# A change to a kernel

A Trainium2 kernel in Tile. Each change is traced through the code before it is run; then its result is given, and at the end why.

## The inputs

From the reference program:

~~~python
D_MODEL = 1024
BATCH = 1
SEQ = 1024
DEPTH = 1
MIX_WIDTH = D_MODEL
GMLP_WIDTH = MIX_WIDTH // 2
RWKV_WIDTH = MIX_WIDTH - GMLP_WIDTH
HEAD_DIM = 64
GMLP_HEADS = GMLP_WIDTH // HEAD_DIM
RWKV_HEADS = RWKV_WIDTH // HEAD_DIM
CHUNK = 128
DECAY_LORA = 32
ICLR_LORA = 32
GATE_LORA = 96
RWKV_PROJ = 3 * RWKV_WIDTH + DECAY_LORA + ICLR_LORA + GATE_LORA
IN_WIDTH = 2 * GMLP_WIDTH + RWKV_PROJ
N_GROUPS = 4
EXPERTS_PER_GROUP = 8
N_EXPERTS = N_GROUPS * EXPERTS_PER_GROUP
TOP_K = 2
EXPERT_HIDDEN = 512
MOE_BLOCK = 128
RMS_EPS = 1e-6
LN_EPS = 1e-5
GN_EPS = 64e-5
kernel_name = "hybrid_gmlp_rwkv7_hmoe_block"
~~~

The reference program's inputs, by name, type and shape:

~~~text
x: float32 [1, 1024, 1024]
c: float32 [1, 1024]
ada_w: float32 [1, 1024, 6144]
ada_b: float32 [1, 6144]
norm1_g: float32 [1, 1024]
w_in: float32 [1, 1024, 2720]
gmlp_ln_w: float32 [1, 512]
gmlp_ln_b: float32 [1, 512]
gmlp_ws: float32 [1, 8, 128, 128]
gmlp_bs: float32 [1, 8, 128]
rwkv_mu: float32 [1, 1696]
rwkv_w0: float32 [1, 512]
rwkv_w2: float32 [1, 32, 512]
rwkv_a0: float32 [1, 512]
rwkv_a2: float32 [1, 32, 512]
rwkv_g2: float32 [1, 96, 512]
rwkv_k_k: float32 [1, 512]
rwkv_k_a: float32 [1, 512]
rwkv_r_k: float32 [1, 8, 64]
rwkv_gn_w: float32 [1, 512]
rwkv_gn_b: float32 [1, 512]
w_out: float32 [1, 1024, 1024]
norm2_g: float32 [1, 1024]
router_group_w: float32 [1, 1024, 4]
router_group_b: float32 [1, 4]
router_expert_w: float32 [1, 1024, 32]
router_expert_b: float32 [1, 32]
moe_w_gate: float32 [1, 32, 1024, 512]
moe_w_up: float32 [1, 32, 1024, 512]
moe_w_down: float32 [1, 32, 512, 1024]
final_norm_g: float32 [1024]
~~~

## The kernel

This version passes the check below. Parts that the changes do not touch are left out, as marked.

~~~python
import itertools
import math
from contextlib import ExitStack, nullcontext
import concourse.bass as bass
import concourse.tile as tile
from concourse import mybir
from concourse.masks import make_identity
from concourse._compat import with_exitstack
F32 = mybir.dt.float32
F32R = mybir.dt.float32r
I32 = mybir.dt.int32
AF = mybir.ActivationFunctionType
OP = mybir.AluOpType
AX = mybir.AxisListType
PSUM = bass.MemoryType.PSUM
DRAM = bass.MemoryType.DRAM
P = 128
D = 1024
S = 1024
KT = D // P
NT = S // P
GW = 512
HD = 64
C = 64
NC_ = S // C
NEXP = 32
NG = 4
EPG = 8
GATE = 96
FH = 512
# ... lines 31 to 41 stand in the diff
RMS_EPS = 1e-6
LN_EPS = 1e-5
GN_EPS = 64e-5
W_GR, W_SOLVE, W_CH = 1.4, 10.0, 0.7
@with_exitstack
def hybrid_block(ctx, tc, a, out):
    nc = tc.nc
    ctx.enter_context(nc.allow_non_contiguous_dma(reason="column layouts"))
    def mm_(*a_, **k_):
        nc.tensor.matmul(*a_, **k_)
    def tr_(*a_, **k_):
        nc.tensor.transpose(*a_, **k_)
    const = ctx.enter_context(tc.tile_pool(name="const", bufs=1))
    dram = ctx.enter_context(tc.tile_pool(name="dram", bufs=1, space=DRAM))
    psmm = ctx.enter_context(tc.tile_pool(name="psmm", bufs=2, space=PSUM))
    pst = ctx.enter_context(tc.tile_pool(name="pst", bufs=2, space=PSUM))
    psc = ctx.enter_context(tc.tile_pool(name="psc", bufs=3, space=PSUM))
    psy = ctx.enter_context(tc.tile_pool(name="psy", bufs=1, space=PSUM))
# ... lines 60 to 65 stand in the diff
    tabd = dram.tile([NEXP * CAP, 2], I32, name="tabd")
    def mm512():
        return psmm.tile([P, 512], F32, name="mm")
    def c512():
        return psc.tile([P, 512], F32, name="pch")
    def t512():
        return pst.tile([P, 512], F32, name="tt")
    ident = const.tile([P, P], F32, name="ident")
    make_identity(nc, ident)
    ones = const.tile([P, P], F32, name="ones")
    nc.vector.memset(ones, 1.0)
# ... lines 77 to 86 left out
    nc.gpsimd.affine_select(out=up, in_=ones, pattern=[[1, P]], compare_op=OP.is_ge, fill=0.0,
                            base=0, channel_multiplier=-1)
    ups = const.tile([P, P], F32, name="ups")
    nc.gpsimd.affine_select(out=ups, in_=ones, pattern=[[1, P]], compare_op=OP.is_gt, fill=0.0,
                            base=0, channel_multiplier=-1)
    gmask = const.tile([P, P], F32, name="gmask")
    for h in range(2):
        r = slice(h * 64, h * 64 + 64)
# ... lines 95 to 97 left out
    nc.vector.tensor_reduce(hmask, ident.rearrange("p (a b) -> p a b", b=32)[:, :, 16:32], axis=AX.XY, op=OP.add)
    ccol = const.tile([P, 16], F32, name="ccol")
    with tc.tile_pool(name="cr", bufs=1, side="right") as cr:
# ... lines 101 to 103 left out
        pv = t512()
# ... lines 105 to 108 left out
    nrow = sum(n for _, n in VN) + 2
# ... lines 110 to 119 left out
    def rsqrt_small(dst, src, scale, eps, n):
        nc.vector.tensor_scalar(dst, src, scale, eps, op0=OP.mult, op1=OP.add)
        nc.gpsimd.tensor_tensor(dst, dst, nhalf[:, :n], op=OP.pow)
# ... lines 123 to 126 left out
    def small_loads():
        with tc.tile_pool(name="vr", bufs=1) as vr:
# ... lines 129 to 139 left out
            pv = t512()
# ... lines 141 to 145 left out
    def lora_weights():
        with tc.tile_pool(name="lr", bufs=1) as lr:
            for i, nm in enumerate(("rwkv_w2", "rwkv_a2")):
# ... lines 149 to 165 left out
    xp = right.enter_context(tc.tile_pool(name="xp", side="right", bufs=2))
# ... lines 167 to 170 left out
    def ada_section(s, pool, bufs, ahead=2):
        aws = [ada_load(s, k, pool, bufs) for k in range(ahead)]
        yield 0.1
        pm = mm512() if s == 1 else psy.tile([P, 512], F32, name="py")
# ... lines 175 to 198 left out
        two = lambda v: v.rearrange("p (j i) -> p j i", i=2)
# ... lines 200 to 213 left out
        def add(self, src, fn, room=None):
# ... lines 215 to 257 left out
    H, Z, V = {}, {}, {}
# ... lines 259 to 261 left out
    def x_transposes():
        def load(t):
            xt = xp.tile([P, D], F32, name="aw", bufs=2)
            nc.sync.dma_start(xt, xv[4 + t])
            return xt
        xt = load(0)
        yield
        for t in range(4):
# ... lines 270 to 279 left out
            if t < 3:
                xt = load(t + 1)
# ... lines 282 to 355 left out
    def unit_prelude(q):
# ... lines 357 to 364 left out
        for ct in range(4):
# ... lines 366 to 368 left out
            r_, k_, v_ = [Z[hf, ct, i][:, qs] for i in range(3)]
# ... lines 370 to 430 left out
        nc.gpsimd.tensor_tensor(yn, yn, rv.unsqueeze(2).to_broadcast([P, 8, HD]), op=OP.mult)
# ... lines 432 to 458 left out
    def rwkv_unit(q):
# ... lines 460 to 532 left out
        for u in range(32):
            for b, r in enumerate((lo, hi)):
                r16 = slice(r.start, r.start + 16)
                mm_(pt[r, u * 16:(u + 1) * 16], GM[r16, u, 32 * b:32 * b + 32], AY[r16, u, 0:16], start=True, stop=True,
                    skip_group_check=True)
# ... lines 538 to 546 left out
        for u in range(32):
            for b, r in enumerate((lo, hi)):
                r16 = slice(r.start, r.start + 16)
                mm_(pt[r16, u * 16:(u + 1) * 16], Y[r, u, :], GM[r, u, 32 * b + 16:32 * b + 32], start=True, stop=True,
                    skip_group_check=True)
# ... lines 552 to 574 left out
        def evacuate(dst, src, flip=False):
            for i, (s_, eng) in enumerate(halves):
                s_ = halves[1 - i][0] if flip else s_
                if eng is nc.vector:
                    eng.tensor_copy(dst[:, s_], src[:, s_])
                else:
                    eng.activation(dst[:, s_], src[:, s_], AF.Copy)
        X["buf"] = [ec.tile([P, 33, 32], F32, name=f"s{i}").rearrange("p a b -> p (a b)") for i in range(2)]
        pr, one = akv(0)
        for hd in heads:
            one(*hd)
        py = None
        for c in range(4):
# ... lines 588 to 590 left out
            if c % 2 == 0:
                py = psy.tile([P, 512], F32, name="py")
            t0 = (c % 2) * 64
            def out_state(l):
                mm_(py[t0:t0 + 64, l * P:(l + 1) * P], AR[l][:, c, 1, :], S_old[:, l, :], start=(l == 0),
                                 stop=False, skip_group_check=True)
            if not first:
                for l in range(4):
                    mm_(pr[64:128, l * P:(l + 1) * P], AR[l][:, c, 0, :], S_old[:, l, :], start=False, stop=True,
                                     skip_group_check=True)
# ... lines 601 to 604 left out
            if not first:
# ... lines 606 to 608 left out
                if cg < NC_ - 1:
                    for h in range(2):
                        r = slice(64 * h, 64 * h + 64)
                        nc.vector.tensor_tensor(Sdec[r], S_old[r, :, r], PC[r, :, c:c + 1].to_broadcast([64, 4, HD]), op=OP.mult)
            yield W_CH
            pu = c512()
            pr, one = akv(c + 1) if c < 3 else (None, lambda *hd: None)
            for l, h, r, o in heads:
                mm_(pu[64:128, o], GM[64:128, l * 8 + 2 * c + h, 0:64], R[64:128, o], start=True, stop=True)
# ... lines 618 to 620 left out
            if cg < NC_ - 1:
                pS = c512()
                for l, h, r, o in heads:
                    mm_(pS[r, l * HD:(l + 1) * HD], KB[l][:, c, r], VU[:, c, o], start=True, stop=True)
                for h in range(2):
                    r = slice(64 * h, 64 * h + 64)
                    p_ = pS[r, 0:256].rearrange("p (l d) -> p l d", l=4)
                    if first:
                        nc.vector.tensor_copy(S_new[r, :, r], p_)
                    else:
                        nc.vector.tensor_tensor(S_new[r, :, r], Sdec[r], p_, op=OP.add)
            for l, h, r, o in heads:
                mm_(py[t0:t0 + 64, o], GM[:, l * 8 + 2 * c + h, 64:128], VU[:, c, o],
                                 start=(first and l + h == 0), stop=True, skip_group_check=True)
            if c % 2:
                bg.append(group_norm(q, X, py, c // 2))
                next(bg[-1])
            yield W_CH
    O = {}
    TS = 32 * max(CAPS)
    tabT = const.tile([64, TS], F32, name="tabT")
    slotno = const.tile([P, TS], F32, name="slotno")
    Mall = const.tile([P, NT, 2, NEXP], F32, name="Mall")
    rks = const.tile([P, NT, 2], F32, name="rks")
    keyc = const.tile([64, NEXP + 1], F32, name="keyc")
    posc = const.tile([64, 2, NEXP], F32, name="posc")
    ecol = const.tile([64, 1], F32, name="ecol")
    rkc = const.tile([64, NEXP], F32, name="rkc")
    acol = const.tile([P, 1], F32, name="acol")
    def sort_consts():
        imp = dict(allow_small_or_imprecise_dtypes=True)
        nc.gpsimd.iota(ecol, pattern=[[0, 1]], base=0, channel_multiplier=1, **imp)
# ... lines 653 to 655 left out
        nc.gpsimd.iota(keyc[:, 0:NEXP], pattern=[[1, NEXP]], base=0, channel_multiplier=0, **imp)
        nc.vector.tensor_copy(keyc[:, NEXP:NEXP + 1], ecol)
        big_ = posc[:, 0, :]
        for c_ in (slice(0, NEXP), slice(NEXP, NEXP + 1)):
            v_ = big_[:, 0:c_.stop - c_.start]
            nc.vector.tensor_scalar(v_, keyc[:, c_], float(FIXED + 1 - NEXP), 0.0, op0=OP.add, op1=OP.max)
            nc.vector.tensor_scalar(keyc[:, c_], keyc[:, c_], -1.0, float(NEXP - 1), op0=OP.mult, op1=OP.add)
            nc.vector.scalar_tensor_tensor(keyc[:, c_], v_, float(2 ** 17), keyc[:, c_], op0=OP.mult, op1=OP.add)
        F = FIXED
        mid = lambda t: t[:, F + 2:F + 27].rearrange("p (j c) -> p j c", c=5)
        nc.gpsimd.iota(rkc, pattern=[[1, NEXP]], base=0, channel_multiplier=0, **imp)
        for i, n, base in ((F, 1, F + 16), (F + 1, 1, F + 5), (F + 27, 2, F + 27)):
            nc.gpsimd.iota(rkc[:, i:i + n], pattern=[[1, n]], base=base, channel_multiplier=0, **imp)
        for c, step, base in ((0, 1, F), (1, 2, F + 17), (2, 2, F + 6), (3, 2, F + 18), (4, 2, F + 7)):
            nc.gpsimd.iota(mid(rkc)[:, :, c], pattern=[[step, 5]], base=base, channel_multiplier=0, **imp)
        nc.gpsimd.iota(mid(rkc)[:, 0:2, 0], pattern=[[1, 2]], base=F + 1, channel_multiplier=0, **imp)
        nc.gpsimd.iota(mid(rkc)[:, 2:3, 0], pattern=[[1, 1]], base=F, channel_multiplier=0, **imp)
        caps = posc[:, 1, :]
        nc.vector.memset(caps, 96.0)
        for v, n in ((caps[:, F:F + 1], 2), (caps[:, F + 27:], 2), (mid(caps)[:, :, 1], 2), (mid(caps)[:, :, 3], 2),
                     (mid(caps)[:, :, 0], 4), (mid(caps)[:, 2:3, 0], 6)):
# ... lines 677 to 682 stand in the diff
    ebase = const.tile([P, NEXP], F32, name="ebase")
    desc = const.tile([P, EPG], F32, name="desc")
    tokid = const.tile([P, NT], I32, name="tokid")
    tokf = const.tile([P, NT], F32, name="tokf")
    def big(i, shape=(P, D), dt=F32):
        return O["op" if i == 0 else "big2" if i in (1, 2, 4, 5, 6, 7) else "big"].tile(list(shape), dt, name=f"b{i}")
    turn = {}
    def big_of(name, *ids):
        turn[name] = turn.get(name, -1) + 1
        return big(ids[turn[name] % len(ids)])
    x1_tile = lambda: big_of("x1", 4, 5, 6, 7)
    gy_tile = lambda: big(3).rearrange("p (t f) -> p t f", t=4)
    soh_tile = lambda: O["op"].tile([P, 4 * TS], F32, name="soh", bufs=1)
    xm_tile = lambda dt=F32: O["op"].tile([P, D], dt, name="xm", bufs=2)
    aw_tile = lambda: O["big"].tile([P, D], F32, name="aw", bufs=2)
    def outproj_setup():
# ... lines 699 to 701 left out
        for _ in range(2):
# ... lines 703 to 706 left out
        nc.gpsimd.dma_start(O["gate1"], modd[0:1, :].to_broadcast([P, D]))
        nc.gpsimd.memset(tabT[0:32], float(S))
# ... lines 709 to 712 left out
    def router_setup():
        op = O["op"]
        nc.vector.memset(Mrun, 0.0)
        nc.gpsimd.iota(ebase, pattern=[[CAP, NEXP]], base=0, channel_multiplier=0, allow_small_or_imprecise_dtypes=True)
        nc.gpsimd.iota(desc, pattern=[[-1, EPG]], base=EPG, channel_multiplier=0, allow_small_or_imprecise_dtypes=True)
        nc.gpsimd.iota(tokid, pattern=[[P, NT]], base=0, channel_multiplier=1)
        nc.gpsimd.iota(tokf, pattern=[[P, NT]], base=-S, channel_multiplier=1, allow_small_or_imprecise_dtypes=True)
        nc.gpsimd.iota(slotno, pattern=[[1, TS]], base=0, channel_multiplier=0, allow_small_or_imprecise_dtypes=True)
        sort_consts()
        for i_, nm in enumerate(("A2", "sh2")):
# ... lines 723 to 727 left out
        nc.gpsimd.dma_start(O["RB"][:, 0:NG], a["router_group_b"].to_broadcast([P, NG]))
        nc.gpsimd.dma_start(O["RB"][:, NG:], a["router_expert_b"].to_broadcast([P, NEXP]))
        n2g = aw_tile()
        nc.gpsimd.dma_start(n2g, a["norm2_g"].to_broadcast([P, D]))
        for i_, nm in enumerate(("sh2", "A2")):
            nc.gpsimd.dma_start(O[nm], modd[1 + i_:2 + i_, :].to_broadcast([P, D]))
# ... lines 734 to 736 left out
        pt = t512()
# ... lines 738 to 743 left out
        pt = t512()
        for k in range(KT):
            mm_(pt[0:1, 0:NG + NEXP], mcol[:, k:k + 1], O["RW"][:, k, :], start=(k == 0), stop=(k == KT - 1))
        crow = soh[0:1, 0:NG + NEXP]
        nc.vector.tensor_tensor(crow, pt[0:1, 0:NG + NEXP], O["RB"][0:1, :], op=OP.add)
        pt = t512()
        mm_(pt[:, 0:NG + NEXP], ones[0:1, :], crow, start=True, stop=True)
        nc.vector.tensor_copy(O["RB"], pt[:, 0:NG + NEXP])
        nc.vector.tensor_tensor(O["RW"], O["RW"], mcol[:, 8:16].unsqueeze(2).to_broadcast([P, KT, NG + NEXP]), op=OP.mult)
# ... lines 753 to 759 left out
    def outproj_a():
        for t in range(2):
            O["ya"].append(tuple(big(8 + 2 * t + i, (P, KT, P), F32R) for i in range(2)))
# ... lines 763 to 771 left out
        for t in range(6):
            x1 = x1_tile() if t < 4 else xm_tile()
            nc.scalar.dma_start(x1, xv[t])
            x1s.append(x1)
# ... lines 776 to 778 left out
        def part(cg, q, wh, wl):
            if q == 0:
                box["pz"] = [mm512(), mm512(), t512()]
            pz = box["pz"]
            cs = slice(cg * 256, cg * 256 + 256)
            for t in range(6):
                yh, yl = O["ya"][t]
                o = pz[t // 2][:, (t % 2) * 256:(t % 2) * 256 + 256]
                for kk in range(2):
                    k = 2 * q + kk
                    for j, (h_, w_) in enumerate(((yh, wh), (yh, wl), (yl, wh))):
                        mm_(o, h_[:, k, :], w_[:, kk, :], start=(t % 2 == 0 and k == 0 and j == 0),
                                         stop=(k == KT - 1 and j == 2), skip_group_check=True)
                yield 0.65
            if q < 3:
                return
            for i in range(3):
                if i % 2 == 0:
                    gy = gy_tile()
                g_ = gy[:, 2 * (i % 2):2 * (i % 2) + 2, :]
                nc.vector.tensor_tensor(g_, pz[i].rearrange("p (t f) -> p t f", t=2),
                                        O["gate1"][:, cs].unsqueeze(1).to_broadcast([P, 2, 256]), op=OP.mult)
                for t in range(2):
                    x1 = x1s[2 * i + t]
                    nc.gpsimd.tensor_tensor(x1[:, cs], x1[:, cs], g_[:, t, :], op=OP.add)
            if cg == 1:
                router_setup()
            if cg % 2:
                for r_ in rows:
                    yield from r_.half(cg // 2)
            yield 0.1
# ... lines 810 to 816 left out
    def outproj_pair(pair, source):
        box = {}
        def part(nh, k, wh, wl):
            if k == 0:
                box["po"] = [(c512 if pair and nh else mm512)() for _ in range(2)]
            if nh == 0 and k == 2:
                x1s = []
                for i in range(2):
                    x1s.append(x1_tile())
                    nc.sync.dma_start(x1s[i], xv[4 + 2 * pair + i])
                box["rows"] = Rows(4 + 2 * pair, x1s)
            for i in range(2):
                yh, yl = O["yb"][i]
                for j, (y_, w_) in enumerate(((yh, wh), (yh, wl), (yl, wh))):
                    mm_(box["po"][i], y_[:, k, :], w_[:, 0, :], start=(k == 0 and j == 0),
                                     stop=(k == KT - 1 and j == 2))
                yield 0.65
            if k < KT - 1:
                return
            ns = slice(nh * 512, nh * 512 + 512)
            gy = gy_tile()
            for i in range(2):
                g_ = gy[:, 2 * i:2 * i + 2, :].rearrange("p a f -> p (a f)")
                x1 = box["rows"].x1[i]
                nc.vector.tensor_tensor(g_, box["po"][i], O["gate1"][:, ns], op=OP.mult)
                nc.vector.tensor_tensor(x1[:, ns], x1[:, ns], g_, op=OP.add)
            if nh == 0:
                yield from box["rows"].half(0)
            yield 0.1
# ... lines 846 to 889 left out
    def expert_counts():
# ... lines 891 to 893 left out
        rank, sums = st_[:, 3 * NEXP + 1:3 * NEXP + 2], st_[:, 3 * NEXP + 2:3 * NEXP + 4]
# ... lines 895 to 903 left out
        def run():
            pc = t512()
            mm_(pc[0:64, 0:NEXP], ones[:, 0:64], Mrun[:, 0], start=True, stop=True)
            for h in range(2):
                mm_(pc[32 * h:32 * h + 32, NEXP:NEXP + 1], Mrun[:, 0], ones[:, 0:1], start=True, stop=True,
                    skip_group_check=True)
# ... lines 910 to 917 left out
            pi, pw = t512(), psy.tile([P, 512], F32, name="py")
# ... lines 919 to 925 left out
        def limits():
# ... lines 927 to 933 left out
            mm_(pc[:, NEXP:3 * NEXP], ones[0:32, :], dg.rearrange("p i e -> p (i e)"), start=True, stop=True,
                skip_group_check=True)
# ... lines 936 to 938 left out
    class Rows:
# ... lines 940 to 942 left out
        def half(self, nh, ps_=t512):
# ... lines 944 to 951 left out
            for i in range(2):
                nc.scalar.activation(junk[:, i * 512:(i + 1) * 512], self.x1[i][:, nh * 512:(nh + 1) * 512], AF.Square,
                                     accum_out=self.ss[:, i, nh:nh + 1])
# ... lines 955 to 972 left out
        def tail(self, second_half=False):
# ... lines 974 to 976 left out
            r2 = T([P, 2], "r2")
# ... lines 978 to 982 left out
            def first_max(xin, n, nm):
                m_, b_ = T([P, 2], nm + "m"), T([P, 2], nm + "b")
# ... lines 985 to 987 left out
                nc.vector.tensor_tensor(q_, xin, bc(m_), op=OP.is_equal)
                nc.vector.tensor_tensor(q_, q_, desc[:, EPG - n:EPG].unsqueeze(1).to_broadcast([P, 2, n]), op=OP.mult)
                nc.vector.tensor_reduce(b_, q_, axis=AX.X, op=OP.max)
                nc.vector.tensor_tensor(q_, q_, bc(b_), op=OP.is_equal)
                return m_, q_
            self.norm(r2)
# ... lines 994 to 996 left out
            nc.vector.tensor_tensor(se, L[:, :, NG:].rearrange("p i (g e) -> p i g e", g=NG),
                                    og.unsqueeze(3).to_broadcast([P, 2, NG, EPG]), op=OP.mult)
            sl = T([P, 2, EPG], "sl")
            nc.vector.tensor_reduce(sl, se.rearrange("p i g e -> p i e g"), axis=AX.X, op=OP.add)
# ... lines 1001 to 1003 left out
            for j, o_ in enumerate((o1, o2)):
                nc.vector.tensor_tensor(M[:, :, j], og.unsqueeze(3).to_broadcast([P, 2, NG, EPG]),
                                        o_.unsqueeze(2).to_broadcast([P, 2, NG, EPG]), op=OP.mult)
# ... lines 1007 to 1011 left out
            pp = t512()[:, 0:2 * NEXP].rearrange("p (i e) -> p i e", i=2)
            mm_(pp, ups, Mc, start=True, stop=False)
            mm_(pp, ones, Mrun, start=False, stop=True)
# ... lines 1015 to 1018 left out
            nc.vector.tensor_tensor(ex[:, :, 0:NG], L[:, :, 0:NG], gm.unsqueeze(2).to_broadcast([P, 2, NG]), op=OP.subtract)
# ... lines 1020 to 1022 left out
            nc.vector.tensor_reduce(sg, ex[:, :, 0:NG], axis=AX.X, op=OP.add)
# ... lines 1024 to 1029 left out
            nc.vector.tensor_copy(ent[:, :, :, 0], tokid[:, t:t + 2].unsqueeze(2).to_broadcast([P, 2, 2]))
            val = O["op"].tile([P, 2, 2, 2, NEXP], F32, name="val", bufs=1)
            for j in range(2):
                nc.vector.tensor_tensor(val[:, :, j, 0], M[:, :, j], tokf[:, t:t + 2].unsqueeze(2).to_broadcast([P, 2, NEXP]), op=OP.mult)
                nc.vector.tensor_tensor(val[:, :, j, 1], M[:, :, j], entf[:, :, j, 1:2].to_broadcast([P, 2, NEXP]), op=OP.mult)
# ... lines 1035 to 1038 left out
            nc.vector.tensor_reduce(rk, jk, axis=AX.X, op=OP.add)
            oh = soh_tile().rearrange("p (i a b) -> p i a b", i=2, a=2)
            for i in range(2):
                for j in range(2):
                    nc.vector.tensor_scalar(oh[:, i, j], slotno, rk[:, i, j:j + 1], None, op0=OP.is_equal)
            yield
            pt = t512()[0:64, 0:TS]
            for i in range(2):
                for j in range(2):
                    mm_(pt, val[:, i, j].rearrange("p a e -> p (a e)"), oh[:, i, j], start=(i + j == 0), stop=(i + j == 2))
# ... lines 1049 to 1052 left out
            nc.vector.tensor_tensor(jk, M, ebase.unsqueeze(1).unsqueeze(1).to_broadcast([P, 2, 2, NEXP]), op=OP.mult)
            nc.vector.tensor_reduce(slf, jk, axis=AX.X, op=OP.add)
            sli = slis[:, t:t + 2]
            nc.vector.tensor_tensor(sli, slf, rk, op=OP.add)
            for i in range(2):
                for j in range(2):
                    def scatter(i=i, j=j):
                        tc.keep_in_program_order(nc.gpsimd.indirect_dma_start(
                            out=tabd, out_offset=bass.IndirectOffsetOnAxis(ap=sli[:, i, j:j + 1], axis=0), in_=ent[:, i, j, :],
                            in_offset=None))
                    scatters.append(scatter)
            yield
            for i in range(2):
                (nc.gpsimd if t >= 4 else nc.sync).dma_start(x1d[(t + i) * P:(t + i + 1) * P, :], self.x1[i])
    WT = gp.tile([P, 8, P], F32, name="WT")
    bsb = gp.tile([P, 4, P], F32, name="bsb")
    def gmlp_consts():
        for h in range(8):
            nc.scalar.dma_start(bsb[64 * (h % 2):64 * (h % 2) + 64, h // 2, :], a["gmlp_bs"][h:h + 1, :].to_broadcast([64, P]))
        for g in range(2):
            pt = mm512()
            wr = xp.tile([P, D], F32, name="aw", bufs=2)[:, 0:512].rearrange("p (h s) -> p h s", h=4)
            nc.scalar.dma_start(wr, a["gmlp_ws"][4 * g:4 * g + 4].rearrange("h t s -> t h s"))
            for i in range(4):
                tr_(pt[:, i * P:(i + 1) * P], wr[:, i, :], ident)
            nc.vector.tensor_tensor(WT[:, 4 * g:4 * g + 4, :], pt.rearrange("p (a f) -> p a f", a=4),
                                    up.unsqueeze(1).to_broadcast([P, 4, P]), op=OP.mult)
            yield 0.5
        tabi = xp.tile([P, D], I32, name="aw", bufs=2)[:, 0:768].rearrange("p (n c) -> p n c", c=2)
        nc.gpsimd.memset(tabi, 0)
        nc.gpsimd.iota(tabi.rearrange("p (a b) c -> p a b c", a=3)[:, :, :, 0], pattern=[[0, 3], [1, P]], base=S,
                       channel_multiplier=0)
        nc.gpsimd.dma_start(tabd.rearrange("(p n) c -> p n c", p=P), tabi)
        zt_ = xp.tile([P, D], F32, name="aw", bufs=2)
# ... lines 1087 to 1093 stand in the diff
            mm_(pt[64 * (h % 2):64 * (h % 2) + 64, (h // 2) * P:(h // 2 + 1) * P], ones[:, 0:64], WT[:, h, :],
                             start=True, stop=True)
        for i in range(4):
            nc.vector.scalar_tensor_tensor(bsb[:, i, :], pt[:, i * P:(i + 1) * P], col("gmlp_ln_b", i), bsb[:, i, :],
                                           op0=OP.mult, op1=OP.add)
    def v_jobs(hf):
        box = {}
        def part(cg, q, wh, wl):
            hh, hl = H[hf]
            if q == 0:
                box["pz"] = [mm512() for _ in range(2)]
                if cg == 0:
                    V[hf] = gp.tile([P, 4, GW], F32, name="v")
            pz, v = box["pz"], V[hf]
            for t in range(4):
                ts_ = slice(t * P, (t + 1) * P)
                o = pz[t // 2][:, (t % 2) * 256:(t % 2) * 256 + 256]
                for kk in range(2):
                    k = 2 * q + kk
                    for j, (h_, w_) in enumerate(((hh, wh), (hh, wl), (hl, wh))):
                        mm_(o, h_[k // 2][:, k % 2, ts_], w_[:, kk, :], start=(t % 2 == 0 and k == 0 and j == 0),
                                         stop=(k == KT - 1 and j == 2), skip_group_check=True)
                yield 0.65
            if q < 3:
                return
            for t in range(4):
                nc.scalar.activation(v[:, t, cg * 256:(cg + 1) * 256], pz[t // 2][:, (t % 2) * 256:(t % 2) * 256 + 256],
                                     AF.Gelu_apprx_tanh)
            if cg == 0:
                return
            for t in range(4):
                st = gp.tile([P, 6], F32, name="lst", bufs=2)
                mv = gp.tile([P, 2], F32, name="lmv", bufs=2)
                rv = gp.tile([P, 1], F32, name="lrv", bufs=2)
                nc.vector.bn_stats(st, v[:, t, :])
                nc.vector.bn_aggr(mv, st)
                rsqrt_small(rv, mv[:, 1:2], 1.0, LN_EPS, 1)
                nc.vector.tensor_scalar(v[:, t, :], v[:, t, :], mv[:, 0:1], rv, op0=OP.subtract, op1=OP.mult)
        for cg in range(2):
            for q in range(4):
                stream.add(w_in[:, 2 * q:2 * q + 2, GW + cg * 256:GW + (cg + 1) * 256],
                           lambda hi, lo, cg=cg, q=q: part(cg, q, hi, lo))
    def u_jobs(hf):
        for i in range(4):
            def done(ps, i=i):
# ... lines 1139 to 1141 left out
                px = mm512()
                for t in range(4):
                    for hh_ in range(2):
                        h = 2 * i + hh_
                        mm_(px[64 * hh_:64 * hh_ + 64, t * P:(t + 1) * P], v[:, t, h * HD:(h + 1) * HD],
# ... lines 1147 to 1149 left out
                nc.vector.scalar_tensor_tensor(mx, px.rearrange("p (a f) -> p a f", a=4), col("gmlp_ln_w", i),
                                               bsb[:, i, :].unsqueeze(1).to_broadcast([P, 4, P]), op0=OP.mult, op1=OP.add)
# ... lines 1152 to 1154 left out
    with tc.tile_pool(name="xs", bufs=1, side="right") as xs:
# ... lines 1156 to 1159 left out
        for t in range(4):
            xt = xs.tile([P, D], F32, name="xt", bufs=4)
            nc.scalar.dma_start(xt, xv[t])
            norm_x(xt)
            for g in range(2):
                pt = c512()
                for i in range(4):
                    k = 4 * g + i
                    tr_(pt[:, i * P:(i + 1) * P], xt[:, k * P:(k + 1) * P], ident)
                nc.scalar.activation(xT[:, 4 * g:4 * g + 4, t * P:(t + 1) * P], pt.rearrange("p (k t) -> p k t", k=4), AF.Copy)
            for _ in range(2):
                next(secs[0], None)
        for s_ in secs:
            for _ in s_:
# ... lines 1174 to 1187 left out
    def at_mark(fn):
        marks.append((len(stream.jobs), fn))
# ... lines 1190 to 1203 left out
        for i, (_, _, room) in enumerate(stream.jobs):
# ... lines 1205 to 1280 left out
    class Ring:
        def __init__(self):
            self.pools = [ctx.enter_context(tc.tile_pool(name="wa", bufs=RING_A))]
            self.n, self.tiles, self.jobs = 0, {}, []
        def new(self):
            i, self.n = self.n % (RING_A + RING_B), self.n + 1
            return self.pools[i >= RING_A].tile([P, 4096], F32, name="wt")
        def load(self, upto):
            while self.n < min(upto, len(self.jobs)):
                i, fn = self.n, self.jobs[self.n]
                self.tiles[i] = self.new()
# ... lines 1292 to 1294 left out
    ring = Ring()
    dyn = lambda v, i: v[bass.ds(i, 1)].rearrange("e p k f -> (e p) k f")
    at = lambda v, e: v[e] if isinstance(e, int) else dyn(v, e)
    def gu_job(e, q):
        def load(w_):
            w4 = w_.rearrange("p (a k f) -> p a k f", a=2, k=4)
            for i, v in enumerate((gview, uview)):
# ... lines 1302 to 1309 left out
    y_, *wo_ = [ring.pools[0].tile([P, 4096], F32, name="wt") for _ in range(3)]
    O["yr"] = y_[:, 0:2048]
# ... lines 1312 to 1314 left out
    for i in range(4):
# ... lines 1316 to 1319 left out
        O["wo"].append(w_)
    first = [NEXP - 1 - i for i in range(FIXED)]
    uses = {}
    def use_order(n, e, e_before):
        uses[n] = (len(ring.jobs), len(ring.jobs) + 1)
        ring.jobs += [gu_job(e, 0), gu_job(e, 1)]
        if n:
            uses[n - 1] += (len(ring.jobs),)
            ring.jobs.append(d_job(e_before))
    for n in range(FIXED):
        use_order(n, first[n], first[n - 1])
    ring.load(1)
    O["extra"] = 1
    for _ in fill:
        pass
    ring.load(RING_A)
    outs.close()
    hw_.__exit__(None, None, None)
    ring.pools.append(ctx.enter_context(tc.tile_pool(name="wb", bufs=RING_B, side="right")))
    ap_ = ctx.enter_context(tc.tile_pool(name="ap", bufs=2, side="right"))
    cnt, eid, idx, wrep = O["counts"]
    gate2 = O["gate2"]
    xgs = [ap_.tile([P, D], F32, name=f"xg{i}", bufs=1) for i in range(3)]
    h2q = h2d.rearrange("t (a f) -> (t a) f", a=4)
    class Block:
        def __init__(self, ix, wt, ng, put):
            self.ix, self.wt, self.ng, self.put = ix, wt, ng, put
        turn = 0
        def gather(self):
            skip = dict(bounds_check=4 * S - 1, oob_is_err=False) if Block.turn >= 3 else {}
            self.xg = xgs[Block.turn % 3]
            Block.turn = Block.turn + 1
            for g in range(self.ng):
                tc.keep_in_program_order(nc.gpsimd.indirect_dma_start(
                    out=self.xg[:, 256 * g:256 * g + 256], out_offset=None, in_=h2q,
                    in_offset=bass.IndirectOffsetOnAxis(ap=self.ix(g), axis=0), **skip))
        def operand(self):
            self.xT = ap_.tile([P, 4, KT, 32], F32, name="xT")
            Block.last = nc.vector.transpose(self.xT[:, 0:self.ng].rearrange("p g k t -> p (g k t)"), self.xg[:, 0:256 * self.ng])
        def gate_up(self, w):
            ps = [mm512() for _ in range(0, self.ng, 2)]
            for k in range(KT):
                w4 = w[k // 4].rearrange("p (a k f) -> p a k f", a=2, k=4)[:, :, k % 4, :]
                for g in range(self.ng):
                    for h in range(4):
                        r = slice(32 * h, 32 * h + 32)
                        mm_(ps[g // 2][r, (g % 2) * 256:(g % 2) * 256 + 256], self.xT[:, g, k, :],
                            w4[:, :, 128 * h:128 * h + 128], start=(k == 0 and g % 2 == 0), stop=(k == KT - 1),
                            skip_group_check=True)
            sg = ap_.tile([P, 4, P], F32, name="sg")
            self.sp = ap_.tile([P, 4, P], F32, name="sp")
            for g0 in range(0, self.ng, 2):
                m = min(2, self.ng - g0)
# ... lines 1373 to 1378 left out
        def act(self):
            self.aT = ap_.tile([P, 4, P], F32, name="aT")
            nc.vector.transpose(self.aT[:, 0:self.ng, :].rearrange("p g t -> p (g t)"),
                                self.sp[:, 0:self.ng, :].rearrange("p g t -> p (g t)"))
        def down(self, w):
            po = [c512() for _ in range(0, self.ng, 2)]
            w3 = w.rearrange("p (k f) -> p k f", k=4)
            for k in range(4):
                for g in range(self.ng):
                    for h in range(4):
                        r = slice(32 * h, 32 * h + 32)
# ... lines 1390 to 1403 stand in the diff
            for g0 in range(0, CAPS[i], 4):
# ... lines 1405 to 1410 stand in the diff
    for b_ in positions[0].blocks:
        b_.operand()
    assert FIXED == 3 and CAPS[0:3] == [3] * 3
    with tc.issue_after(Block.last.ins):
        for t_ in xgs:
            nc.vector.memset(t_[:, 768:1024], 0.0)
        O["limits"]()
    ovt = ap_.tile([1, 3, OVM + 1], I32, name="ovt", bufs=1)
    novt = ap_.tile([1, 1], I32, name="novt", bufs=1)
# ... lines 1420 to 1426 stand in the diff
        thr = lt[:, 0:8 * NEXP].rearrange("p (a b) -> p a b", a=NEXP)
        nc.gpsimd.iota(thr, pattern=[[0, NEXP], [P, 8]], base=0, channel_multiplier=0, allow_small_or_imprecise_dtypes=True)
        nc.vector.tensor_tensor(thr, over.unsqueeze(2).to_broadcast([P, NEXP, 8]), thr, op=OP.is_gt)
        nc.vector.tensor_reduce(nb, thr, axis=AX.X, op=OP.add)
        nc.vector.tensor_tensor_scan(en, ones[:, 0:NEXP], nb, 0.0, op0=OP.mult, op1=OP.add)
        nc.vector.tensor_sub(st, en, nb)
        nc.vector.tensor_scalar(over, over, 0.0, None, op0=OP.max)
        nc.vector.tensor_tensor_scan(ps_, ones[:, 0:NEXP], over, 0.0, op0=OP.mult, op1=OP.add)
        nc.vector.tensor_sub(ps_, ps_, over)
        nc.vector.tensor_sub(dv, ps_, cap)
        nc.vector.tensor_sub(dv, dv, base)
        nc.vector.tensor_scalar(dv, dv, float(OVB), None, op0=OP.add)
        yield
        ov = ap_.tile([1, 3, OVM + 1], F32, name="ov", bufs=1)
        fi = ap_.tile([1, OVM], F32, name="fi", bufs=1)
        nc.gpsimd.iota(fi, pattern=[[1, OVM]], base=0, channel_multiplier=0, allow_small_or_imprecise_dtypes=True)
        le = lt[0:1].rearrange("p (a b) -> p a b", a=OVM)
        nc.vector.tensor_tensor(le, en[0:1].unsqueeze(1).to_broadcast([1, OVM, NEXP]),
                                fi.unsqueeze(2).to_broadcast([1, OVM, NEXP]), op=OP.is_le)
        nc.vector.memset(ov, 0.0)
        nc.vector.tensor_reduce(ov[:, 0, 1:], le, axis=AX.X, op=OP.add)
        nc.vector.tensor_scalar(ov[:, 0], ov[:, 0], float(NEXP - 1), None, op0=OP.min)
# ... lines 1449 to 1455 stand in the diff
            g_ = l2[:, 0]
            nc.vector.scalar_tensor_tensor(g_, st[0:1], -float(m), v, op0=OP.mult, op1=OP.add)
            nc.vector.tensor_sub(dgv[:, 0:NEXP - 1], g_[:, 1:NEXP], g_[:, 0:NEXP - 1])
            nc.vector.tensor_tensor(lm, le, dgv.unsqueeze(1).to_broadcast([1, OVM, NEXP]), op=OP.mult)
            o_ = ov[:, 1 + i, 1:]
            nc.vector.tensor_reduce(o_, lm, axis=AX.X, op=OP.add)
            nc.vector.tensor_scalar(o_, o_, g_[:, 0:1], None, op0=OP.add)
            nc.vector.scalar_tensor_tensor(o_, fi, float(m), o_, op0=OP.mult, op1=OP.add)
            nc.vector.tensor_scalar(o_, o_, 0.0, float(top), op0=OP.max, op1=OP.min)
            yield
        nc.vector.scalar_tensor_tensor(ov[:, 1], ov[:, 0], float(CAP // 32), ov[:, 1], op0=OP.mult, op1=OP.add)
# ... lines 1467 to 1469 left out
        sel = ap_.tile([P, 3, 2 * NT], F32, name="sel", bufs=1)
        M16, j16 = Mall.rearrange("p t j e -> p (t j) e"), lt[:, 0:2 * NT * NEXP].rearrange("p (a e) -> p a e", e=NEXP)
        for i, v in enumerate((base, cap, dv)):
            nc.vector.tensor_tensor(j16, M16, v.unsqueeze(1).to_broadcast([P, 2 * NT, NEXP]), op=OP.mult)
            nc.vector.tensor_reduce(sel[:, i], j16, axis=AX.X, op=OP.add)
# ... lines 1475 to 1479 left out
        nc.vector.tensor_tensor(rowi.rearrange("p t j -> p (t j)"), sel[:, 0], rk, op=OP.add)
# ... lines 1481 to 1483 left out
    def expert_at(n):
        if n < FIXED:
            return first[n]
        if n not in expert:
            expert[n] = nc.values_load(eid[0:1, n:n + 1], engines=SPE, min_val=0, max_val=NEXP - 1)
        return expert[n]
    planned = FIXED
    for n in range(NEXP):
        while planned < min(n + 4, NEXP):
            use_order(planned, expert_at(planned), expert_at(planned - 1))
            planned += 1
            if planned == NEXP:
                uses[NEXP - 1] += (len(ring.jobs),)
                ring.jobs.append(d_job(expert_at(NEXP - 1)))
        g0, g1 = uses[n][0:2]
        ring.load(g0 + RING_A + RING_B)
        w = [ring.take(i) for i in (g0, g1)]
        for b_ in positions[n].blocks:
            b_.gate_up(w)
        if n:
            w = ring.take(uses[n - 1][2])
            for b_ in positions[n - 1].blocks:
                b_.down(w)
        for b_ in positions[n].blocks:
            b_.act()
        if n + 1 < NEXP:
            for b_ in positions[n + 1].blocks:
                b_.operand()
        if n + 2 < NEXP:
            for b_ in positions[n + 2].blocks:
                b_.gather()
        if scatters:
            scatters.pop(0)()
# ... lines 1517 to 1528 stand in the diff
        bi = nc.values_load(ovt[0:1, 1, bass.ds(i, 1)], min_val=0, max_val=NEXP * CAP // 32 - 4)
        ri = nc.values_load(ovt[0:1, 2, bass.ds(i, 1)], min_val=0, max_val=OVR - P)
        ti = ap_.tile([P, 4], I32, name="te")
        tf = ap_.tile([P, 4], F32, name="tf")
        tw = ap_.tile([P, 4, 2], F32, name="tw")
        t32 = tabd.rearrange("(b s) c -> b s c", s=32)[bass.ds(bi, 4)]
        for h in range(4):
            nc.sync.dma_start(tw[32 * h:32 * h + 32].bitcast(I32), t32.rearrange("b s c -> s b c"))
        nc.vector.tensor_copy(tf, tw[:, :, 0].bitcast(I32))
        nc.vector.tensor_scalar(ti, tf, 4.0, acol, op0=OP.mult, op1=OP.add)
        b = Block(lambda g: ti[:, g:g + 1], lambda g: tw[:, g, 1:2], 4,
                  ysd[OVB:YROWS, :][bass.ds(ri, P), :].rearrange("(g t) f -> t g f", t=32))
        b.gather()
        b.operand()
        wt = [ring.new() for _ in range(3)]
        for j, job in enumerate((gu_job(ei, 0), gu_job(ei, 1), d_job(ei))):
            job(wt[j])
# ... lines 1546 to 1568 stand in the diff
        'router_expert_w', 'router_expert_b', 'moe_w_gate', 'moe_w_up', 'moe_w_down', 'final_norm_g']
_SHAPES = {'x': (1024, 1024), 'gmlp_ws': (8, 128, 128), 'gmlp_bs': (8, 128), 'ada_w': (1024, 6144),
           'w_in': (1024, 2720), 'w_out': (1024, 1024), 'rwkv_w2': (32, 512), 'rwkv_a2': (32, 512),
           'rwkv_g2': (96, 512), 'rwkv_r_k': (1, 512), 'router_group_w': (1024, 4),
           'router_expert_w': (1024, 32), 'moe_w_gate': (32, 1024, 512), 'moe_w_up': (32, 1024, 512),
           'moe_w_down': (32, 512, 1024), 'final_norm_g': (1, 1024)}
def kernel(**inputs):
    import numpy as _np
    import concourse.bacc as _bacc
    import concourse.tile as _tile
    from concourse import mybir as _mybir
# ... lines 1580 to 1587 left out
    o = nc.dram_tensor("out_0_dram", (S, D), _mybir.dt.float32, kind="ExternalOutput").ap()
# ... lines 1589 to 1591 left out
    return r.results[0]["out_0_dram"].reshape(1, S, D)
~~~

## The check

Each version is built for the chip and then run in the instruction-level simulator with its race detector on. The run must end, and the outputs must be finite and agree with the reference within bounds. A version can fail by a data race, a semaphore race, a deadlock, NaN or inf, wrong values, a read of memory that it has not written, or a refusal by the build. The simulator fills memory that was never written with NaN and refuses most reads of bytes that still belong to an earlier tile. Tile gives a tile its slot at its first write; tiles of one tag take their slots in the order in which the code first writes them, while other ready work may be reordered; a deadlock over slots is found when the kernel is built. The race detector takes semaphore waits and drains, with what follows from them, as order. Queue order serves between TensorE's matmuls and transposes, except in the row-tile case below; on another engine it does not order a compute instruction's write after an earlier compute instruction's read, whatever the distance. It also counts as data races, when nothing orders them, two engines on one PSUM bank and 32-partition quadrant, reads included; two matmuls from different row tiles of one tiling mode into one bank and quadrant; and two Pool instructions in which different Q7 cores both read or both write the same 16 partitions, the cores being counted from each operand's start partition. A wait on an engine's compute instruction covers its earlier compute instructions. Most reads of SBUF or PSUM bytes last written under another tensor's name are refused, padding included.

## Change 1, to the kernel above

~~~diff
--- before.py
+++ after.py
@@ -31,11 +31,13 @@
 CAP = 1536
 FIXED = 3
 CAPS = [3] * FIXED + [2, 3] + [4, 2, 3, 2, 3] * 2 + [6, 2, 3, 2, 3] + [4, 2, 3, 2, 3] * 2 + [2, 2]
-BASES = [32 * sum(CAPS[:i]) for i in range(NEXP)]
+TAIL = 2
+TG = sum(CAPS[NEXP - TAIL:])
 OVM = 32
-OVB = 32 * sum(CAPS)
+OVB = 32 * sum(CAPS[:NEXP - TAIL])
 OVR = 2 * S
-YROWS = OVB + OVR
+YROWS = OVB + OVR + 32 * TG
+BASES = [32 * sum(CAPS[:i]) + OVR * (i >= NEXP - TAIL) for i in range(NEXP)]
 RING_A, RING_B = 4, 5
 QS = S // 4
 KAPPA = math.exp(-0.5)
@@ -60,6 +62,7 @@
     h2d = dram.tile([S + P, D], F32, name="h2d")
     x1d = dram.tile([S, D], F32, name="x1d")
     ysd = dram.tile([YROWS, D], F32, name="ysd")
+    ysx = dram.tile([32 * TG, D], F32, name="ysx")
     yd = [dram.tile([P, KT, S // 2], F32, name=f"yd{i}") for i in range(2)]
     xTd = dram.tile([P, KT, S // 2], F32, name="xTd")
     modd = dram.tile([4, D], F32, name="modd")
@@ -677,6 +680,8 @@
             nc.vector.memset(v, 32.0 * n)
         nc.vector.tensor_tensor_scan(posc[:, 0, :], ones[0:64, 0:NEXP], caps, 0.0, op0=OP.mult, op1=OP.add)
         nc.vector.tensor_sub(posc[:, 0, :], posc[:, 0, :], caps)
+        last_ = posc[:, 0, NEXP - TAIL:]
+        nc.vector.tensor_scalar(last_, last_, float(OVR), None, op0=OP.add)
         for i in range(4):
             nc.vector.memset(acol[32 * i:32 * i + 32], float(i))
     Mrun = const.tile([P, 2, NEXP], F32, name="Mrun")
@@ -1087,7 +1092,7 @@
         nc.gpsimd.memset(zt_, 0.0)
         nc.gpsimd.dma_start(h2d[S:S + P, :], zt_)
         nc.gpsimd.dma_start(ysd[OVB:YROWS, :].rearrange("(p n) d -> p n d", p=P),
-                            zt_.unsqueeze(1).to_broadcast([P, OVR // P, D]))
+                            zt_.unsqueeze(1).to_broadcast([P, (YROWS - OVB) // P, D]))
         yield 0.5
         pt = mm512()
         for h in range(8):
@@ -1390,14 +1395,18 @@
                         mm_(po[g // 2][r, (g % 2) * 256:(g % 2) * 256 + 256], self.aT[:, g, 32 * k:32 * k + 32],
                             w3[:, k, 256 * h:256 * h + 256], start=(k == 0 and g % 2 == 0), stop=(k == 3),
                             skip_group_check=True)
-            yo = ap_.tile([P, 4, 256], F32, name="yo")
+            yo = self.yo = ap_.tile([P, 4, 256], F32, name="yo")
             for g0 in range(0, self.ng, 2):
                 m = min(2, self.ng - g0)
                 nc.vector.tensor_tensor(yo[:, g0:g0 + m, :], po[g0 // 2][:, 0:256 * m].rearrange("p (g f) -> p g f", g=m),
                                         gate2.unsqueeze(1).to_broadcast([P, m, 256]), op=OP.mult)
             for h in range(4):
-                nc.scalar.dma_start(self.put[:, :, 256 * h:256 * h + 256], yo[32 * h:32 * h + 32, 0:self.ng, :])
-    slots = lambda r, n: ysd[r:r + 32 * n, :].rearrange("(g t) f -> t g f", t=32)
+                (nc.sync if self.kept else nc.scalar).dma_start(self.put[:, :, 256 * h:256 * h + 256],
+                                                                yo[32 * h:32 * h + 32, 0:self.ng, :])
+        kept = False
+    def slots(r, n):
+        y_ = ysd[r:r + 32 * n, :] if r < OVB else ysx[r - OVB - OVR:r - OVB - OVR + 32 * n, :]
+        return y_.rearrange("(g t) f -> t g f", t=32)
     class Position:
         def __init__(self, i):
             self.blocks = []
@@ -1405,6 +1414,9 @@
                 n = min(4, CAPS[i] - g0)
                 self.blocks.append(Block(lambda g, g0=g0: idx[:, g0 + g, i:i + 1], lambda g, g0=g0: wrep[:, g0 + g, i:i + 1], n, slots(BASES[i] + 32 * g0, n)))
     positions = [Position(i) for i in range(NEXP)]
+    for p_ in positions[NEXP - TAIL:]:
+        for b_ in p_.blocks:
+            b_.kept = True
     for ps_ in positions[0:2]:
         for b_ in ps_.blocks:
             b_.gather()
@@ -1420,7 +1432,7 @@
     rowi = ap_.tile([P, NT, 2], I32, name="rowi", bufs=1)
     def lists():
         cn, base, cap = cnt[:, 0], cnt[:, 1], cnt[:, 2]
-        lt = ap_.tile([P, OVM * NEXP], F32, name="lt", bufs=1)
+        lt = O["lt"] = ap_.tile([P, OVM * NEXP], F32, name="lt", bufs=1)
         l5 = ap_.tile([P, 7, NEXP], F32, name="l5", bufs=1)
         over, nb, en, st, dv, gv, ps_ = (l5[:, i] for i in range(7))
         nc.vector.tensor_sub(over, cn, cap)
@@ -1449,7 +1461,8 @@
         yield
         nc.vector.tensor_scalar(gv[0:1], cap[0:1], 1.0 / 32, None, op0=OP.mult)
         l2 = ap_.tile([1, 2, NEXP], F32, name="l2", bufs=1)
-        lm = ap_.tile([1, OVM * NEXP], F32, name="lm", bufs=1).rearrange("p (a b) -> p a b", a=OVM)
+        O["lm"] = ap_.tile([P, OVM * NEXP], F32, name="lm", bufs=1)
+        lm = O["lm"][0:1].rearrange("p (a b) -> p a b", a=OVM)
         dgv = l2[:, 1]
         nc.vector.memset(dgv, 0.0)
         for i, (v, m, top) in enumerate(((gv[0:1], 4, CAP // 32 - 4), (ps_[0:1], P, OVR - P))):
@@ -1517,12 +1530,56 @@
         if n > 1:
             with tc.issue_after(Block.last.ins):
                 next(listing, None)
+    xs_ = [ring.new() for _ in range(2)]
+    row = lambda v, t: v[t // 4][:, (t % 4) * D:(t % 4 + 1) * D]
+    for t in range(NT):
+        nc.sync.dma_start(row(xs_, t), x1d[t * P:(t + 1) * P, :])
+    y1s = [ring.new() for _ in range(2)]
+    def rows_of(dst, t, j, **k_):
+        nc.gpsimd.indirect_dma_start(out=dst, out_offset=None, in_=ysd,
+                                     in_offset=bass.IndirectOffsetOnAxis(ap=rowi[:, t, j:j + 1], axis=0), **k_)
+    def normed(t, xt, y_, fing, engines):
+        s2, r2 = ap_.tile([P, 1], F32, name="s2"), ap_.tile([P, 1], F32, name="r2f", bufs=4)
+        nc.scalar.activation(y_, xt, AF.Square, accum_out=s2)
+        rsqrt_small(r2, s2, 1.0 / D, RMS_EPS, 1)
+        nc.vector.scalar_tensor_tensor(y_, xt, r2, fing, op0=OP.mult, op1=OP.mult)
+        engines[t % len(engines)].dma_start(out[t * P:(t + 1) * P, :], y_)
+    turn_ = Block.turn
+    spare = [xgs[turn_ % 3], xgs[(turn_ + 1) % 3], O["lt"], O["lm"]]
+    fing = xgs[(turn_ + 2) % 3]
+    iq = ap_.tile([P, P], F32, name="iq", bufs=1)
+    nc.gpsimd.iota(iq, pattern=[[4, P]], base=0, channel_multiplier=0, allow_small_or_imprecise_dtypes=True)
+    nc.vector.tensor_scalar(iq, iq, acol, None, op0=OP.add)
+    kept = [(b_, g) for p_ in positions[NEXP - TAIL:] for b_ in p_.blocks for g in range(b_.ng)]
+    tk = ap_.tile([P, TG], F32, name="tk", bufs=1)
+    for i, (b_, g) in enumerate(kept):
+        nc.vector.tensor_copy(tk[:, i:i + 1], b_.ix(g))
+    hots = []
+    for t in range(NT):
+        oh = spare[t // 2][:, (t % 2) * 512:(t % 2) * 512 + 512].rearrange("p (g t) -> p g t", g=TG)
+        nc.vector.scalar_tensor_tensor(oh, tk.unsqueeze(2).to_broadcast([P, TG, P]), -4.0 * P * t,
+                                       iq.unsqueeze(1).to_broadcast([P, TG, P]), op0=OP.add, op1=OP.is_equal)
+        hots.append(oh)
+    for t in range(NT):
+        rows_of(row(y1s, t), t, 0)
+    for t in range(NT):
+        nc.vector.tensor_add(row(xs_, t), row(xs_, t), row(y1s, t))
+        rows_of(row(xs_, t), t, 1, compute_op=OP.add)
     w = ring.take(uses[NEXP - 1][2])
     for b_ in positions[NEXP - 1].blocks:
         b_.down(w)
-    fx = [ring.new() for _ in range(2)]
+    nc.scalar.dma_start(fing, a["final_norm_g"].to_broadcast([P, D]))
     for t in range(NT):
-        nc.sync.dma_start(fx[t // 4][:, (t % 4) * D:(t % 4 + 1) * D], x1d[t * P:(t + 1) * P, :])
+        pz = [(mm512 if t % 2 else t512)() for _ in range(2)]
+        for i, (b_, g) in enumerate(kept):
+            for h in range(4):
+                r = slice(32 * h, 32 * h + 32)
+                mm_(pz[h // 2][:, (h % 2) * 256:(h % 2) * 256 + 256], hots[t][r, i, :], b_.yo[r, g, :],
+                    start=(i == 0 and h % 2 == 0), stop=(i == TG - 1), skip_group_check=True)
+        xt = row(xs_, t)
+        for h in range(2):
+            nc.vector.tensor_tensor(xt[:, 512 * h:512 * h + 512], xt[:, 512 * h:512 * h + 512], pz[h], op=OP.add)
+        normed(t, xt, row(y1s, t), fing, (nc.scalar, nc.sync))
     nov = nc.values_load(novt[0:1, 0:1], min_val=1, max_val=OVM + 1)
     with tc.For_i(1, nov) as i:
         ei = nc.values_load(ovt[0:1, 0, bass.ds(i, 1)], min_val=0, max_val=NEXP - 1)
@@ -1546,23 +1603,20 @@
         b.gate_up(wt)
         b.act()
         b.down(wt[2])
-    fin = [ring.new() for _ in range(4)]
-    fing = xgs[0]
-    nc.scalar.dma_start(fing, a["final_norm_g"].to_broadcast([P, D]))
-    part = lambda t, j: fin[t // 2][:, (2 * (t % 2) + j) * D:(2 * (t % 2) + j + 1) * D]
-    for t in range(NT):
-        for j in range(2):
-            nc.gpsimd.indirect_dma_start(out=part(t, j), out_offset=None, in_=ysd,
-                                         in_offset=bass.IndirectOffsetOnAxis(ap=rowi[:, t, j:j + 1], axis=0))
-    for t in range(NT):
-        xt, y1, y2 = fx[t // 4][:, (t % 4) * D:(t % 4 + 1) * D], part(t, 0), part(t, 1)
-        nc.vector.tensor_add(y1, y1, y2)
-        nc.vector.tensor_add(xt, xt, y1)
-        s2, r2 = ap_.tile([P, 1], F32, name="s2"), ap_.tile([P, 1], F32, name="r2f", bufs=4)
-        nc.scalar.activation(y2, xt, AF.Square, accum_out=s2)
-        rsqrt_small(r2, s2, 1.0 / D, RMS_EPS, 1)
-        nc.vector.scalar_tensor_tensor(y1, xt, r2, fing, op0=OP.mult, op1=OP.mult)
-        (nc.sync if t % 2 else nc.scalar).dma_start(out[t * P:(t + 1) * P, :], y1)
+        nc.sync.dma_start(ysd[OVB + OVR:YROWS, :], ysx)
+        fx = [ring.new() for _ in range(2)]
+        fin = [ring.new() for _ in range(4)]
+        gain = xgs[Block.turn % 3]
+        nc.scalar.dma_start(gain, a["final_norm_g"].to_broadcast([P, D]))
+        part = lambda t, j: fin[t // 2][:, (2 * (t % 2) + j) * D:(2 * (t % 2) + j + 1) * D]
+        for t in range(NT):
+            nc.sync.dma_start(row(fx, t), x1d[t * P:(t + 1) * P, :])
+            for j in range(2):
+                rows_of(part(t, j), t, j)
+        for t in range(NT):
+            nc.vector.tensor_add(part(t, 0), part(t, 0), part(t, 1))
+            nc.vector.tensor_add(row(fx, t), row(fx, t), part(t, 0))
+            normed(t, row(fx, t), part(t, 1), gain, (nc.sync,))
 _INS = ['x', 'c', 'ada_w', 'ada_b', 'norm1_g', 'w_in', 'gmlp_ln_w', 'gmlp_ln_b', 'gmlp_ws', 'gmlp_bs',
         'rwkv_mu', 'rwkv_w0', 'rwkv_w2', 'rwkv_a0', 'rwkv_a2', 'rwkv_g2', 'rwkv_k_k', 'rwkv_k_a',
         'rwkv_r_k', 'rwkv_gn_w', 'rwkv_gn_b', 'w_out', 'norm2_g', 'router_group_w', 'router_group_b',
~~~

### Trace

1. Hunks in order.
- Constants: `TAIL = 2`, `TG = 2+2 = 4`. `CAPS` sums to 9+5+28+16+28+4 = 90. `OVB` goes from 2880 to 32·86 = 2752; `YROWS = 2752+2048+128 = 4928`; `BASES[30] = 2752+2048 = 4800`, `BASES[31] = 4864`.
- New DRAM tile `ysx` [128, 1024].
- `posc[:, 0, 30:]` gains `OVR`.
- The zero fill of `ysd[OVB:YROWS]` covers 2176 rows, 17 per partition.
- `down` keeps `self.yo`; kept blocks store from `nc.sync`; `slots` sends rows at or above `OVB` to `ysx`.
- Blocks of positions 30 and 31 get `kept = True`.
- `lt` is recorded in `O`; `lm` grows to 128 partitions.
- New tail: `xs_`, `y1s` from the ring; `tk`, `iq`, `hots`; gathers; one-hot matmuls into `pz` (tags `mm`, `tt`); `normed`.
- The old final block moves into the `For_i` body, behind a copy of `ysx` into `ysd[4800:4928]`.

2. Constants. `2176 / 128 = 17` divides exactly. `slots(4800, 2)` gives `ysx[0:64]` and `slots(4864, 2)` gives `ysx[64:128]`. The scan gives position 30 the base 32·86 = 2752; adding 2048 gives 4800, equal to `BASES[30]`. The overflow slice `ysd[OVB:YROWS][ds(ri, P)]` with `ri ≤ 1920` ends at row 4800 and stays off the tail rows.

3. Gathers before the loop. Are the rows named by `rowi` written? Tokens of tail positions point at rows 4800..4927, and overflow tokens at 2752..4799. Both ranges are zero-filled, and nothing stores there before `For_i`. Rows below 2752 come from `down` of positions 0..29; position 29 runs `down` at n = 30, inside the loop. No unwritten read arises.

4. Slots of `yo`. The tag has `bufs=2` from `ap_`. Position 30 (`CAPS` 2, one block) writes its `yo` at n = 31, and position 31 writes its own after the loop. Both live until the last one-hot matmul: two tiles in two slots. The next `yo` is in the loop body, after those readers.

5. Ring slots. Nine slots rotate. At the end of n = 31 only the down weights of position 31 still have a reader to come. That was the last job loaded, so `xs_` (2) and `y1s` (2) take the four following slots, whose tiles were read by n = 31 or earlier. In the body `wt` (3), `fx` (2) and `fin` (4) make nine consecutive calls, and any nine consecutive indices split 4 to `wa` and 5 to `wb`. That fits exactly. The lines of `ring.take` are left out.

6. `spare` and `fing`. With gathers two positions ahead, the last gather is issued at n = 29, and all `operand` reads end at n = 30. The writes to `xgs` follow reads of the same tiles, which Tile tracks. `lt` and `lm` are [128, 1024] fp32, so `t // 2` in 0..3 and columns 0:512 or 512:1024 fit; 512 = `TG`·128. `lm` took 4 KiB of every partition already, so no space grows there; `iq` and `tk` add about 0.5 KiB. Whether `lists()` has finished by n = 31 rests on yields partly left out; 30 `next` calls exceed the visible ones.

7. One-hot values. `tk` holds `4·token + acol`, if `idx` follows the form of `ti`; its lines are left out. `iq[p, c] = 4c + acol[p]`. For t = 0, `oh` is 1 where token = c; for t = 7, where token − 896 = c. Padding tokens of at least 1024 give a value of at least 128 at t = 7 and never match. All inputs start at partition 0.

8. The one-hot matmuls. The line is `mm_(pz[h // 2][:, (h % 2) * 256:...], hots[t][r, i, :], b_.yo[r, g, :], ...)` with `r = slice(32 * h, 32 * h + 32)`. Run for t = 0, i = 0:
- h = 0: operands on partitions 0..31, K = 32, M = 128, N = 256; output `pz[0]` columns 0:256, partitions 0..127.
- h = 1: operands on partitions 32..63; output `pz[0]` columns 256:512, partitions 0..127.
- h = 2: partitions 64..95; `pz[1]` columns 0:256.
- h = 3: partitions 96..127; `pz[1]` columns 256:512.

Each `pz` tile is [128, 512] fp32, 2 KiB per partition, one bank. The Trainium skill, "TensorE: Matmul & The Clock Gate", states that the row of the tile position follows the partition where the operands start, and that matmuls in distinct row groups run concurrently. So h = 0 is row tile 0 and h = 1 is row tile 32, both with 32 rows and 128 columns.

9. Do these two collide? Both write bank `pz[0]` on all four quadrants, back to back, in the same tiling mode. The Trainium skill, "PSUM — Partial Sum Buffer", states that different row tiles cannot access one bank at the same time, that software must synchronise them, and that disjoint columns in one bank and quadrant still collide. The check does not take queue order across row tiles. Tile gives two TensorE instructions queue order only, and the code adds no wait or drain between h = 0 and h = 1. `skip_group_check=True` concerns the accumulation group, not ordering. The pair repeats for h = 2, 3, and again from h = 1 to the next i's h = 0, for every t.

10. Does the passing code close it? `gate_up` and `down` slice `r` on the output, which gives column tiles with full-row operands. In `rwkv_unit`, the loops over `(lo, hi)` move the output partitions with the operand rows (`pt[r, ...]`, `pt[r16, ...]`), so the row tiles land in different quadrants. The new lines move the operand rows and keep the output on `[:, ...]`. The suspicion stands.

11. Accumulation bits. `start` is set at i = 0 for h = 0 and h = 2, once per bank, clearing all four quadrants. h = 1 and h = 3 then overwrite on clear bits, and i = 1..3 add. The sums would be right if ordered.

12. Remaining places. `rows_of(row(xs_, t), t, 1, compute_op=OP.add)` is issued from GpSimd, where accumulation is allowed. It follows the `tensor_add` on the same slice of `xs_` and precedes the PSUM add, both tracked. `normed` writes `y_` on ScalarE and then on VectorE, linked through `r2`. In the body `out` is written again after the first stores, at loop entry or later. The `ysx` copy precedes the body's gathers on `ysd`. All of these except the accumulating gather come after the first matmul pair.

13. Forecast. Indices, space and slots close on the printed lines, so the build is expected to succeed. The matmuls of step 8 run on every input, before the dynamic loop, and put two row tiles into one bank and quadrant with no wait between them. The first failure expected is a PSUM bank conflict in `pz[0]` at t = 0, reported as a data race.

Verdict before the run: it fails with a data race (chance of passing: 10 in 100).

### Result

The version failed with a data race.

~~~text
PsumBankConflict: PSUM bank conflict (core 0): PE WRITE(tt_14189) and the earlier PE WRITE(tt_14189) both use PSUM bank 3, partitions 0-31, and nothing orders them: the earlier instruction is PE instruction #8751 and engine PE is only synchronized with PE instructions through #8718. PSUM collision: two Tensor Engine matmuls from different row tiles (stationary operands at SBUF partitions 0 and 32, tiling mode 32x128) write the same PSUM bank quadrant (partitions 0-127 and 0-127) without ordering. The PE array runs different row tiles of one tiling mode concurrently; on trn2 this is NRT error 1004 (PSUM_COLLISION) at 4 or more fp32 columns per matmul and silently wrong sums at 1-2 columns.
Prior Instruction I-14191 :  PE Matmult wait:S[DVE_49]>=1500 out=[dt.float32@tt_14189_set:[[512, 128], [1, 256]]] in=[dt.float32@yo_14057_set:[[1024, 32], [1, 256]], dt.float32@xg0_8167_set:[[1024, 32], [1, 128]]] start_tensor_calc=True stop_tensor_calc=False tile_size=(32, 128) tile_position=(0, 0) 
Current Instruction I-14192 :  PE Matmult out=[dt.float32@tt_14189_set+256:[[512, 128], [1, 256]]] in=[dt.float32@yo_14057_set+32768:[[1024, 32], [1, 256]], dt.float32@xg0_8167_set+32768:[[1024, 32], [1, 128]]] start_tensor_calc=False stop_tensor_calc=False tile_size=(32, 128) tile_position=(32, 0) 
~~~

## Trying a fix

Steps 8 and 9 found this: I-14191 and I-14192 are h = 0 and h = 1 at tile positions (0, 0) and (32, 0), both in tt_14189, bank 3. Each row tile needs its own bank; separate tiles supply four and keep the four row tiles independent.

~~~diff
--- before.py
+++ after.py
@@ -1571,13 +1571,13 @@
     nc.scalar.dma_start(fing, a["final_norm_g"].to_broadcast([P, D]))
     for t in range(NT):
-        pz = [(mm512 if t % 2 else t512)() for _ in range(2)]
+        pz = [mm512(), mm512(), t512(), t512()]
         for i, (b_, g) in enumerate(kept):
             for h in range(4):
                 r = slice(32 * h, 32 * h + 32)
-                mm_(pz[h // 2][:, (h % 2) * 256:(h % 2) * 256 + 256], hots[t][r, i, :], b_.yo[r, g, :],
-                    start=(i == 0 and h % 2 == 0), stop=(i == TG - 1), skip_group_check=True)
+                mm_(pz[h][:, 0:256], hots[t][r, i, :], b_.yo[r, g, :],
+                    start=(i == 0), stop=(i == TG - 1), skip_group_check=True)
         xt = row(xs_, t)
-        for h in range(2):
-            nc.vector.tensor_tensor(xt[:, 512 * h:512 * h + 512], xt[:, 512 * h:512 * h + 512], pz[h], op=OP.add)
+        for h in range(4):
+            nc.vector.tensor_tensor(xt[:, 256 * h:256 * h + 256], xt[:, 256 * h:256 * h + 256], pz[h][:, 0:256], op=OP.add)
         normed(t, xt, row(y1s, t), fing, (nc.scalar, nc.sync))
     nov = nc.values_load(novt[0:1, 0:1], min_val=1, max_val=OVM + 1)
~~~

Each bank now receives one row tile, with its own `start` at i = 0. The next t reuses the two `mm` and two `tt` slots only after the vector adds have read them, so no extra PSUM is needed and no slot deadlock is expected. The adds cover all 1024 columns and read only written ones. The remaining risk is a later fault in the gathers, the left-out lines or the loop body. Chance of passing: 83 in 100.

The patched version passed the check.

The run confirms that one bank per row tile removes the conflict and that no later fault was hidden on the checked inputs; the patched version was not run on a chip. It cures the fault and adds no wait inside a t. It gives up an overlap: t and t + 1 used different tags before, and now the matmuls of t + 1 wait for the adds of t. The `pch` and `py` banks could have alternated. No other printed place shows the slip.

## Why change 1 failed

The rule that decides the case: different row tiles of one tiling mode must not write one bank and quadrant unsynchronised, disjoint columns included. It comes from the Trainium skill, "PSUM — Partial Sum Buffer". Before the change no such pair arose in the expert blocks: `down` and `gate_up` slice the output, which gives column tiles on disjoint quadrants. By that page the fault is real on a chip too: these matmuls write 256 columns (chip not run).

The trace in hindsight. Steps 8 and 9 decided it. The failing run settles that the build succeeds, so the slot and space counts of steps 4 to 6 held, and that nothing was reported before this pair. Steps 5 (`ring.take`), 6 (yields of `lists()`) and 7 (form of `idx`) rested on left-out lines; step 10 rested on `lo` and `hi`, whose definition is not printed, without saying so. The patched version keeps those lines and passed, so on the checked inputs nothing in them fails, and the sums of step 11 come out right once the row tiles have separate banks. No second fault showed.

To carry over. Where matmuls take their operands from different row groups, in slices of 32 or 64 partitions, and their outputs share a 32-partition quadrant, list the PSUM bank each slice writes: two row tiles of one tiling mode need separate banks or a wait there, since disjoint columns of one bank do not separate them.
